# Hybrid convolution, pooling and gating mixer with routed experts and norms

A Trainium2 kernel in raw Bass, and a series of changes to it. Each change is traced through the code, then its result is given.

The kernel runs a token mixer over three token tiles, then a router, then experts applied in rounds of `C` gathered rows, then a final normalisation. SP streams weight chunks into the `raw` slots; ACT makes the high part in `w_hi`, the vector engine the remainder in `w_lo`, and PE sums three products per chunk in PSUM, with `raw_full`, `hi_ready`, `lo_ready` and `w_used` counting the chunks around the ring. GpSimd gathers token rows from `x1_dram` and scatters expert rows into `y_dram`, two rows per token. After `experts_done`, SP loads those rows into `yrows`, and the finish adds them to `ALPHA` times `tok`, normalises and stores. All order between engines comes from explicit semaphores.

## The inputs

The reference program's inputs, by name, type and shape:

~~~text
x_prompt: float32 [1, 256, 2048]
x_sample: float32 [8, 8, 2048]
state_conv: float32 [1, 8, 2, 768]
state_pool: float32 [1, 8, 15, 512]
w_in: float32 [1, 2048, 4352]
conv_w: float32 [1, 3, 768]
sgu_ln_g: float32 [1, 768]
sgu_ln_b: float32 [1, 768]
sgu_w: float32 [1, 6, 128, 128]
sgu_b: float32 [1, 6, 128]
pool_w: float32 [1, 4, 128, 128]
pool_scale: float32 [1, 512]
w_out: float32 [1, 2048, 2048]
ln1_g: float32 [1, 2048]
ln1_b: float32 [1, 2048]
router_group_w: float32 [1, 2048, 4]
router_group_b: float32 [1, 4]
router_expert_w: float32 [1, 2048, 16]
router_expert_b: float32 [1, 16]
expert_w_gate: float32 [1, 16, 2048, 512]
expert_w_up: float32 [1, 16, 2048, 512]
expert_w_down: float32 [1, 16, 512, 2048]
ln2_g: float32 [1, 2048]
ln2_b: float32 [1, 2048]
~~~

## The kernel

This version passes the check below. Parts that the changes do not touch are left out, as marked.

~~~python
import concourse.bass as bass
from concourse import mybir
FP32 = mybir.dt.float32
F32R = mybir.dt.float32r
INT32 = mybir.dt.int32
ALU = mybir.AluOpType
ACT = mybir.ActivationFunctionType
AXX = mybir.AxisListType.X
P = 128
ALPHA = 2 ** 0.25
EPS = 1e-5
class Tally:
    def __init__(self, sem):
        self.sem, self.value, self.base, self.per = sem, 0, 0, None
    def inc(self, instruction):
        instruction.then_inc(self.sem, 1)
        self.value = self.value + 1
        self.base += 1
        return self.value
    def enter(self, turn, per):
        self.start, self.per = self.base, per
        self.value = self.base + turn * per
    def leave(self, turns):
        assert self.base - self.start == self.per, (self.base - self.start, self.per)
        self.base = self.value = self.start + self.per * turns
def hybrid_trunk_kernel(nc, x_prompt, x_sample, state_conv, state_pool, w_in, conv_w, sgu_ln_g,
# ... lines 27 to 30 left out
    D = x_prompt.shape[2]
    SEQ = x_prompt.shape[1]
    NB, NT = x_sample.shape[0:2]
    NTOK = SEQ + NB * NT
    TILES = [(0, P), (P, P), (SEQ, NTOK - SEQ)]
    KT = D // P
    CONV = state_conv.shape[3]
    POOL = state_pool.shape[3]
    CHW = D - CONV - POOL
    CT, HT, PT = CONV // P, CHW // P, POOL // P
    PBUF = state_pool.shape[2]
    WINDOWS = (2, 4, 8, 16)
    NG, NE = rg_w.shape[2], re_w.shape[2]
    EG = NE // NG
    F = w_gate.shape[3]
    FT = F // P
    GW = 2 * P
    CK = 8
    CH = CK * GW
    RING = 3
    G_P, G_V, G_U, G_H, G_C, G_B, G_O = 0, 2, 5, 8, 11, 14, 17
    G_END = G_O + D // GW
    CHUNKS1 = 2 * G_END
    TB0 = 6
    uses = [f"x{i}{q}" for i in range(3) for q in range(4)]
    uses += ["par", "spool", "sconv"]
    uses += [f"pool{g}" for g in range(PT)] + ["pout0", "pout1", "ws0", "ws1", "wsb"]
    uses += [f"v{i}{q}" for i in range(3) for q in range(2)]
    uses += [f"mix{h}" for h in range(HT)] + ["z0", "z1"]
    USE = {name: n for n, name in enumerate(uses)}
    USE_O = len(uses)
    USE_R = USE_O + 2 * (G_END - G_O)
    uses = ["bias"] + [f"r{i}{q}" for i in range(3) for q in range(4)] + ["lgT", "lg", "pos"]
    USE.update({name: USE_R + n for n, name in enumerate(uses)})
    USE_E = USE_R + len(uses)
    C = 68
    ROUNDS = -(-NTOK // C)
    STEPS = ROUNDS * NE
    ECH = 12
    LEAD = 6
    BIG = 4096.0
    KB = 1024
    base = (nc.sbuf_base + 63) // 64 * 64
    def at(name, offset, shape, dt=FP32):
        return nc.alloc_sbuf_tensor_at(name, shape, dt, offset=base + offset, align_bytes=4)
    RAW0 = 0
    RING_HI = RAW0 + 6 * 8 * KB
    RING_LO = RING_HI + 24 * KB
    TOK0 = RING_LO + 24 * KB
    XA = TOK0 + 24 * KB
    XT_B = KT * NTOK * 4
    YT_HI0, YT_LO0 = XA + 2 * XT_B, XA + 3 * XT_B
    MISC = XA + 4 * XT_B
# ... lines 84 to 92 left out
    ROW = NTOK * 4
    T0 = RAW0 + 24 * KB
    ZW = 2 + SEQ + NB * (2 + NT)
    PW = PBUF + SEQ + NB * (PBUF + NT)
# ... lines 97 to 127 left out
    CO = MISC + PT * ROW
# ... lines 129 to 159 left out
    def little(name, shape, dt=FP32):
        n = 4
        for d in shape[1:]:
            n *= d
        t = at(name, small[0], shape, dt)
        small[0] += n
        assert small[0] <= CO
        return t
# ... lines 168 to 173 left out
    LG = NG + 1
# ... lines 175 to 191 left out
    ps = nc.alloc_psum_tensor("ps", [P, 8, 512], FP32)
    S = nc.alloc_semaphore
# ... lines 194 to 229 left out
    xg_zero = S("xg_zero")
    gathered, scattered = S("gathered"), S("scattered")
    silu_ready, a_ready = S("silu_ready"), S("a_ready")
    aT_full, aT_hi_ready, aT_lo_ready = S("aT_full"), S("aT_hi_ready"), S("aT_lo_ready")
    xg_hi_ready = S("xg_hi_ready")
    y_read, yout_free = S("y_read"), S("yout_free")
    result_row_ready = S("result_row_ready")
    experts_done = S("experts_done")
    fin_in = [[S(f"fin_in{i}{w}") for w in range(2)] for i in range(3)]
    ln2_in = S("ln2_in")
    fin_step, fin_std = S("fin_step"), S("fin_std")
    fin_alpha = S("fin_alpha")
    fin_pair, fin_first = S("fin_pair"), S("fin_first")
    fin_var, fin_scale = S("fin_var"), S("fin_scale")
    fin_norm, fin_gain = S("fin_norm"), S("fin_gain")
    fin_ready = [S(f"fin_ready{i}") for i in range(3)]
    y_out = S("y_out")
    x1_dram = nc.dram_tensor("x1_rows", (NTOK, D), FP32).ap()
    y_dram = nc.dram_tensor("result_rows_dram", (2 * NTOK, D), FP32).ap()
    def tb(n):
        return n % 2, n // 2 + 1
    def wait_read(eng, *names):
        for name in names:
            b, full = tb(USE[name])
            eng.wait_ge(tb_free[b], full)
    def wait_group_read(eng, g):
        eng.wait_ge(pair_free[g % 3], g // 3 + 1)
    win_v = w_in[0].rearrange("(p t) n -> p t n", t=KT)
    wout_v = w_out[0].rearrange("(j p) n -> p j n", p=P)
    COL_P, COL_V = 3 * CONV + 2 * CHW, 3 * CONV + CHW
    x_tiles = [x_prompt[0, 0:P, :], x_prompt[0, P:SEQ, :], x_sample.rearrange("b t d -> (b t) d")]
    HALF_O = (1, 0)
    def wait_alone(eng, sem, value, turns):
        eng.wait_ge(sem, value)
        eng.sem_inc(turns, 1)
    def small_inputs(sp):
        sp.dma_start(par_nat[0:3 * CT, :], conv_w[0].rearrange("k (j p) -> (k j) p", p=P))\
           .then_inc(par_in, 16)
        sp.dma_start(par_nat[3 * CT:3 * CT + PT, :], pool_scale[0].rearrange("(j p) -> j p", p=P))\
           .then_inc(par_in, 16)
        sp.dma_start(poolw[:, :, :], pool_w[0].rearrange("g c d -> c g d")).then_inc(par_in, 16)
        sp.dma_start(brow, sgu_b[0:1]).then_inc(par_in, 16)
        sp.dma_start(sconv_nat[:, :], state_conv[0].rearrange("b r c -> (b r) c")).then_inc(state_in, 16)
        sp.dma_start(spool_nat[:, :], state_pool[0].rearrange("b r c -> (b r) c")).then_inc(state_in, 16)
        sp.dma_start(ws_nat[:, :, :], sgu_w[0].rearrange("h t s -> t h s")).then_inc(sgu_in, 16)
        sp.wait_ge(pool_const, 5)
        for b in range(NB):
            sp.dma_start(wsb_nat[NT * b:NT * (b + 1), :, NT * b:NT * (b + 1)],
                          sgu_w[0][:, 0:NT, 0:NT].rearrange("h t s -> t h s")).then_inc(sgu_in, 16)
        sp.dma_start(sg_g[:, :], sgu_ln_g[0:1, :].to_broadcast([P, CHW])).then_inc(gb_in, 16)
        sp.dma_start(sg_b[:, :], sgu_ln_b[0:1, :].to_broadcast([P, CHW])).then_inc(gb_in, 16)
        sp.dma_start(new_pool_sample[0][:, 0:PBUF - NT, :], state_pool[0][:, NT:PBUF, :])\
           .then_inc(copy_out, 16)
    def sp_program(sp):
        def load_x(i):
            m = TILES[i][1]
            sp.dma_start(tok[0:m, i, :], x_tiles[i]).then_inc(x_in[i], 16)
        load_x(0)
        load_x(1)
# ... lines 289 to 308 left out
        def out_chunk(c, k, h, col):
            wait_alone(sp, lo_ready, c - RING + 1, sp_turns)
            sp.dma_start(raw[k][:, :].rearrange("p (t n) -> p t n", t=CK),
                         wout_v[:, CK * h:CK * h + CK, col]).then_inc(raw_full[k], 16)
# ... lines 313 to 319 left out
    def pool_program(pool):
        pool.memset(ident[:, :], 0.0).then_inc(pool_const, 1)
        pool.memset(ones[:, :], 1.0).then_inc(pool_const, 1)
        pool.iota(slots_i[:, :], [[1, P]], base=1, channel_multiplier=0).then_inc(pool_const, 1)
# ... lines 324 to 339 left out
    def group_products(pe, g, acts, halves, turn=0, turns_at=0, wait_half=None):
        hi, lo = acts
        pair = g % 3
        if g >= 3:
            pe.wait_ge(pair_free[pair], g // 3 + turn * (turns_at // 3))
        for n in range(2):
            if n and wait_half:
                pe.wait_ge(*wait_half)
            k = (2 * g + n) % 3
            pe.wait_ge(lo_ready, 2 * g + n + 1 + turn * (2 * turns_at))
            wh = w_hi[k][:, :].rearrange("p (t n) -> p t n", t=CK)
            wl = w_lo[k][:, :].rearrange("p (t n) -> p t n", t=CK)
            for t in range(CK):
                kt = CK * halves[n] + t
                for f in range(2):
                    out = ps[:, 2 * pair + f, 0:NTOK]
                    col = slice(P * f, P * (f + 1))
                    pe.matmul(out, wh[:, t, col], hi[:, kt, :], start=(n == 0 and t == 0), stop=False)
                    pe.matmul(out, wh[:, t, col], lo[:, kt, :], start=False, stop=False)
                    last = pe.matmul(out, wl[:, t, col], hi[:, kt, :], start=False,
                                     stop=(n == 1 and t == CK - 1))
            last.then_inc(w_used, 1)
    def pe_mixer(pe):
        def bank_of(n, add=0):
            b, full = tb(n)
            if n >= 2:
                pe.wait_ge(tb_free[b], full - 1 + add)
            return b, ps[:, TB0 + b, :]
        pe.wait_ge(pool_const, 6)
        for i, (t0, m) in enumerate(TILES):
            pe.wait_ge(x_in[i], 16)
            for q in range(4):
                b, bank = bank_of(USE[f"x{i}{q}"])
                for t in range(4):
                    last = pe.transpose(bank[:, P * t:P * t + m], tok[0:m, i, 4 * q + t::KT],
                                        ident[0:m, 0:m])
                last.then_inc(tb_full[b], 1)
        X, Y = (xT_hi, xT_lo), (yT_hi, yT_lo)
        wait_read(pe, "x22", "x23")
        group_products(pe, 0, X, (0, 1))
        group_products(pe, 1, X, (0, 1))
        pe.wait_ge(par_in, 16 * 4)
        b, bank = bank_of(USE["par"])
        n = 3 * CT + PT
        pe.transpose(bank[:, 0:n], par_nat[:, :], ident[0:n, 0:n]).then_inc(tb_full[b], 1)
        pe.wait_ge(state_in, 32)
        b, bank = bank_of(USE["spool"])
        for j in range(PT):
            last = pe.transpose(bank[:, P * j:P * j + NB * PBUF], spool_nat[:, P * j:P * (j + 1)],
                                ident[0:NB * PBUF, 0:NB * PBUF])
        last.then_inc(tb_full[b], 1)
        b, bank = bank_of(USE["sconv"])
        for j in range(CT):
            last = pe.transpose(bank[:, 2 * NB * j:2 * NB * (j + 1)], sconv_nat[:, P * j:P * (j + 1)],
                                ident[0:2 * NB, 0:2 * NB])
        last.then_inc(tb_full[b], 1)
        group_products(pe, 2, X, (0, 1))
# ... lines 397 to 433 left out
        for h in range(HT):
# ... lines 435 to 443 left out
            pe.matmul(out.rearrange("p (b t) -> p b t", b=NB), one,
                      brow[:, h:h + 1, 0:NT].to_broadcast([1, NB, NT]),
                      start=False, stop=True).then_inc(tb_full[b], 1)
        group_products(pe, 7, X, (0, 1))
        with pe.Fori(0, 3) as s:
# ... lines 449 to 481 left out
        out_tokens(7)
    def split_hi(act, c, turn=0, per=0):
        k = c % 3
        act.wait_ge(raw_full[k], 16 * (c // 3 + 1) + turn * (16 * per // 3))
        if c >= RING:
            act.wait_ge(w_used, c - RING + 1 + turn * per)
        act.activation(w_hi[k][:, :], raw[k][:, :], ACT.Copy).then_inc(hi_ready, 1)
    def split_lo(dve, c, turn=0, per=0):
        k = c % 3
        dve.wait_ge(hi_ready, c + 1 + turn * per)
        dve.tensor_tensor(w_lo[k][:, :], raw[k][:, :], w_hi[k][:, :].bitcast(FP32), ALU.subtract)\
           .then_inc(lo_ready, 1)
    def act_mixer(act):
        def copy_use(name, out, in_of):
            b, full = tb(USE[name])
            act.wait_ge(tb_full[b], full)
            act.activation(out, in_of(ps[:, TB0 + b, :]), ACT.Copy).then_inc(tb_free[b], 1)
        def copy_group(g, out):
            pair = g % 3
            act.wait_ge(w_used, 2 * g + 2)
            act.activation(out, ps[:, 2 * pair:2 * pair + 2, 0:NTOK], ACT.Copy)\
               .then_inc(pair_free[pair], 1)
        def y_hi(first, n):
            act.activation(yT_hi[:, first:first + n, :], tmp[:, 0:n, :], ACT.Copy).then_inc(yhi_ready, 1)
        for i, (t0, m) in enumerate(TILES):
            for q in range(4):
                if (i, q) == (1, 2):
                    split_hi(act, 0)
                b, full = tb(USE[f"x{i}{q}"])
                act.wait_ge(tb_full[b], full)
                act.activation(xT_hi[:, 4 * q:4 * q + 4, t0:t0 + m],
                               ps[:, TB0 + b, :].rearrange("p (t c) -> p t c", t=4)[:, :, 0:m],
                               ACT.Copy).then_inc(xhi_ready, 1)
        def sample_new(g2, width, hist):
            return g2.rearrange("p j (b t) -> p j b t", b=NB)[:, :, :, hist:hist + NT]
        for g in range(G_O + 1):
            if g > 0:
                split_hi(act, 2 * g)
            split_hi(act, 2 * g + 1)
            if g in (1, 2):
                k = g - 1
# ... lines 523 to 531 left out
                    out = pext[:, 2 * k + f, PBUF + SEQ:PW].rearrange("p (b t) -> p b t", b=NB)
                    last = act.activation(out[:, :, PBUF:PBUF + NT],
                                          ps[:, 2 * k + f, SEQ:NTOK].rearrange("p (b t) -> p b t", b=NB),
                                          ACT.Copy)
                    last.then_inc(pair_free[k] if f else act_step, 1)
            if g == 2:
                copy_use("par", parT[:, :], lambda bank: bank[:, 0:3 * CT + PT])
                for j in range(PT):
                    b, full = tb(USE["spool"])
                    act.wait_ge(tb_full[b], full)
                    out = pext[:, j, PBUF + SEQ:PW].rearrange("p (b t) -> p b t", b=NB)
                    act.activation(out[:, :, 0:PBUF],
                                   ps[:, TB0 + b, P * j:P * j + NB * PBUF].rearrange("p (b t) -> p b t", b=NB),
                                   ACT.Copy).then_inc(tb_free[b] if j == PT - 1 else act_step, 1)
                copy_use("sconv", zstate[:, :, :],
                         lambda bank: bank[:, 0:CT * 2 * NB].rearrange("p (j c) -> p j c", j=CT))
            if g == 3:
                wait_read(act, f"pool{PT - 2}", f"pool{PT - 1}")
# ... lines 550 to 589 left out
            if g == 17:
# ... lines 591 to 596 left out
                act.dma_start(new_conv_sample[0].rearrange("b r c -> (b r) c"), z_out[2:2 + 2 * NB, :])\
                   .then_inc(small_out, 16)
                act.dma_start(lng[:, :], ln1_g[0:1, :].to_broadcast([P, D])).then_inc(gb_in, 16)
                act.dma_start(lnb[:, :], ln1_b[0:1, :].to_broadcast([P, D])).then_inc(gb_in, 16)
                act.dma_start(rg_nat[:, :, :], rg_w[0].rearrange("(p t) n -> p t n", t=KT)).then_inc(rw_in, 16)
                act.dma_start(re_nat[:, :, :], re_w[0].rearrange("(p t) n -> p t n", t=KT)).then_inc(rw_in, 16)
                act.dma_start(rbias[:, 0:NG], rg_b[0:1, :]).then_inc(rw_in, 16)
                act.dma_start(rbias[:, NG:NG + NE], re_b[0:1, :]).then_inc(rw_in, 16)
        def copy_out_group(k, turn=0):
            g = G_O + k
            pair = g % 3
            act.wait_ge(w_used, 2 * g + 2 + 6 * turn)
            if k >= 3 or not isinstance(turn, int):
                b, full = tb(USE_O + 2 * k + 1)
                act.wait_ge(tb_full[b], full - 3 + 3 * turn)
            act.activation(mixT[k % 3][:, :, :], ps[:, 2 * pair:2 * pair + 2, 0:NTOK], ACT.Copy)\
               .then_inc(pair_free[pair], 1)
# ... lines 614 to 624 left out
    def dve_mixer(dve):
        steps = Tally(dve_step)
        def link(instruction):
            dve.wait_ge(dve_step, steps.inc(instruction))
        def y_lo(first, n, count):
            dve.wait_ge(yhi_ready, count)
            dve.tensor_tensor(yT_lo[:, first:first + n, :], tmp[:, 0:n, :],
                              yT_hi[:, first:first + n, :].bitcast(FP32), ALU.subtract)\
               .then_inc(ylo_ready, 1)
            dve.wait_ge(ylo_ready, count)
        def norm_scale():
            dve.tensor_scalar(vstd[:, :], vmv[:, :, 1], EPS, None, ALU.add).then_inc(var_ready, 1)
        link(dve.memset(pext[:, :, :], 0.0))
        link(dve.memset(vmv[:, :, :], 1.0))
        dve.wait_ge(pool_const, 9)
        link(dve.reciprocal(rcount[:, :], rcount[:, :]))
        for i, (t0, m) in enumerate(TILES):
            for q in range(4):
                if (i, q) == (1, 2):
                    split_lo(dve, 0)
                b, full = tb(USE[f"x{i}{q}"])
                dve.wait_ge(xhi_ready, 4 * i + q + 1)
                dve.tensor_tensor(xT_lo[:, 4 * q:4 * q + 4, t0:t0 + m],
                                  ps[:, TB0 + b, :].rearrange("p (t c) -> p t c", t=4)[:, :, 0:m],
                                  xT_hi[:, 4 * q:4 * q + 4, t0:t0 + m].bitcast(FP32), ALU.subtract)\
                   .then_inc(tb_free[b], 1)
        def samples(t, j, hist):
            return t[:, j, hist + SEQ:].rearrange("p (b t) -> p b t", b=NB)
        def new(t):
            return t[:, SEQ:NTOK].rearrange("p (b t) -> p b t", b=NB)
        for g in range(G_O + 2):
            if g > 0:
                split_lo(dve, 2 * g)
            split_lo(dve, 2 * g + 1)
            if g == 2:
                wait_read(dve, "spool")
                wait_group_read(dve, 1)
                wait_group_read(dve, 0)
                src, w = pext, 1
                for n, dst in enumerate((sum_a, sum_b, sum_a, sum_b)):
                    lo_ = 2 * w - 1
                    link(dve.tensor_tensor(dst[:, n:PT, lo_:PW], src[:, n:PT, lo_:PW],
                                           src[:, n:PT, lo_ - w:PW - w], ALU.add))
                    w *= 2
                    s_ = dst
# ... lines 670 to 686 left out
            if g == 3:
                wait_read(dve, "par")
                for j in range(PT):
                    b, full = tb(USE[f"pool{j}"])
# ... lines 691 to 695 left out
            if g == 6:
# ... lines 697 to 705 left out
                for i, (t0, m) in enumerate(TILES):
# ... lines 707 to 709 left out
                    dve.scalar_tensor_tensor(out=vtok[0:m, i, :], in0=vtok[0:m, i, :],
                                             scalar=vrstd[0:m, i:i + 1], in1=sg_b[0:m, :],
                                             op0=ALU.mult, op1=ALU.add).then_inc(vn_ready, 1)
            if g in (7, 8, 9):
                k, pair = g - 7, (g - 2) % 3
# ... lines 715 to 766 left out
        def residual(k, turn=0):
# ... lines 768 to 772 left out
            dve.scalar_tensor_tensor(out=tok[:, 0:2, col], in0=tok[:, 0:2, col], scalar=ALPHA,
                                     in1=ps[:, TB0 + b, :].rearrange("p (i c) -> p i c", i=2),
                                     op0=ALU.mult, op1=ALU.add).then_inc(tb_free[b], 1)
            b2, full2 = tb(n + 1)
            dve.wait_ge(tb_full[b2], full2 + 3 * turn)
# ... lines 778 to 804 left out
        residual(7)
        dve.wait_ge(dve_step, steps.value)
        for i, (t0, m) in enumerate(TILES):
            link(dve.bn_aggr(vmv[0:m, i, :], xstats[0:m, i, :, :].rearrange("p a b -> p (a b)")))
# ... lines 809 to 814 left out
    RAW_BASE = [0, 0, 0]
    for c in range(CHUNKS1):
        RAW_BASE[c % 3] += 1
    def raw_slot(j):
        k = (j + 3) % 6
        return k, RAW_BASE[k] if k < 3 else 0
    HALVES, HRING, HC = 2 * ECH, 2 * RING, CH // 2
    def half(ring, m):
        k = (2 * CHUNKS1 + m) % HRING
        return ring[k // 2][:, HC * (k % 2):HC * (k % 2 + 1)]
    def x_use(n, q):
        b, full = tb(USE_E + q)
        return b, full + 2 * n
    def each_expert(eng, r, step):
        with eng.Fori(0, NE - 1) as e:
            step(r * NE + e, e, False)
        step(r * NE + NE - 1, NE - 1, True)
    def each_round(eng, one_round):
        one_round(0)
        eng.wait_ge(facts_ready, 1)
        most = eng.value_load(fullest[0:1, 0:1], min_val=0, max_val=NTOK)
        with eng.If(most > C):
            with eng.Fori(1, ROUNDS) as r:
                with eng.If(most > r * C):
                    one_round(r)
    gate_v = w_gate[0].rearrange("e (p t) f -> p e t f", t=KT)
    up_v = w_up[0].rearrange("e (p t) f -> p e t f", t=KT)
    down_v = w_down[0].rearrange("e (j p) d -> p e j d", p=P)
    FH = F // 2
    def sp_expert(sp, n, e, first):
        one = bass.ds(e, 1)
        for j in range(ECH):
            k, base_ = raw_slot(j)
            if first and j == 3:
                sp.wait_ge(lo_ready, CHUNKS1)
            if first and j == 6:
                for i, (t0, m) in enumerate(TILES):
                    sp.wait_ge(x1_ready[i], 1)
                    sp.dma_start(x1_dram[t0:t0 + m, :], tok[0:m, i, :]).then_inc(x1_stored, 16)
            wait_alone(sp, lo_ready, CHUNKS1 - 10 + 2 * j + n * HALVES, sp_turns)
            if j < 4:
                dst, src = raw[k][:, :].rearrange("p (t f) -> p t f", t=4), gate_v[:, one, 4 * j:4 * j + 4, :]
            elif j < 8:
                h, t = (j - 4) // 2, 8 * (j % 2)
                dst = raw[k][:, :].rearrange("p (t f) -> p t f", t=8)
                src = up_v[:, one, t:t + 8, FH * h:FH * (h + 1)]
            else:
                dst, src = raw[k][:, :].rearrange("p (j d) -> p j d", j=1), down_v[:, one, j - 8:j - 7, :]
            sp.dma_start(dst, src.rearrange("p e t f -> p (e t) f")).then_inc(raw_full[k], 16)
    def sp_experts(sp):
        sp.wait_ge(ylo_ready, 7)
        sp.wait_ge(small_out, 16 * (4 + NB))
        sp_expert(sp, 0, 0, True)
        with sp.Fori(1, NE) as e:
            sp_expert(sp, e, e, False)
        sp.wait_ge(facts_ready, 1)
        most = sp.value_load(fullest[0:1, 0:1], min_val=0, max_val=NTOK)
        with sp.If(most > C):
            with sp.Fori(1, ROUNDS) as r:
                with sp.If(most > r * C):
                    with sp.Fori(0, NE) as e:
                        sp_expert(sp, r * NE + e, e, False)
    def sp_finish(sp):
        sp.dma_start(lng[:, :], ln2_g[0:1, :].to_broadcast([P, D])).then_inc(ln2_in, 16)
        sp.dma_start(lnb[:, :], ln2_b[0:1, :].to_broadcast([P, D])).then_inc(ln2_in, 16)
        sp.wait_ge(experts_done, 1)
        for i, (t0, m) in enumerate(TILES):
            for w in range(2):
                sp.dma_start(yrows[i][0:m, w, :], y_dram.rearrange("(t w) d -> t w d", w=2)[t0:t0 + m, w, :])\
                  .then_inc(fin_in[i][w], 16)
        y_tiles = [y_prompt[0, 0:P, :], y_prompt[0, P:SEQ, :], y_sample.rearrange("b t d -> (b t) d")]
        for i, (t0, m) in enumerate(TILES):
            sp.wait_ge(fin_ready[i], 1)
            sp.dma_start(y_tiles[i], tok[0:m, i, :]).then_inc(y_out, 16)
        sp.wait_ge(y_out, 16 * 3)
        sp.wait_ge(copy_out, 16)
        sp.wait_ge(small_out, 16 * (4 + NB))
    def pool_experts(pool):
# ... lines 893 to 910 left out
        for i in (0, 2):
            m = TILES[i][1]
            pool.wait_ge(xg_ready[i], 1)
            pool.tensor_tensor(tok[0:m, i, :], tok[0:m, i, :], lnb[0:m, :], ALU.add).then_inc(x1_ready[i], 1)
        pool.wait_ge(x1_stored, 16 * 3)
        def gather(n):
            wait_alone(pool, rows_ready, n + 1, pool_turns)
            pool.indirect_dma_start(
                out=xg[0:C, :], out_offset=None, in_=x1_dram,
                in_offset=bass.IndirectOffsetOnAxis(ap=gather_row[0:C, 0:1], axis=0),
                bounds_check=NTOK - 1, oob_is_err=False).then_inc(gathered, 16)
        def step(n, e, last):
            if not last:
                gather(n + 1)
            if not (isinstance(n, int) and n == 0):
                wait_alone(pool, scattered, 16 * n, pool_turns)
                pool.sem_inc(yout_free, 1)
            pool.tensor_copy(result_row[0:C, :], result_rows[0:C, bass.ds(n, 1)])\
                .then_inc(result_row_ready, 1)
            wait_alone(pool, result_row_ready, n + 1, pool_turns)
            wait_alone(pool, y_read, n + 2, pool_turns)
            pool.indirect_dma_start(
                out=y_dram, out_offset=bass.IndirectOffsetOnAxis(ap=result_row[0:C, 0:1], axis=0),
                in_=yout[0:C, :], in_offset=None,
                bounds_check=2 * NTOK - 1, oob_is_err=False).then_inc(scattered, 16)
            if last:
                wait_alone(pool, scattered, 16 * n + 16, pool_turns)
        def one_round(r):
            gather(r * NE)
            step(r * NE, 0, False)
            with pool.Fori(1, NE - 1) as e:
                step(r * NE + e, e, False)
            step(r * NE + NE - 1, NE - 1, True)
        each_round(pool, one_round)
        pool.sem_inc(experts_done, 1)
    def pool_finish(pool):
        pool.wait_ge(fin_alpha, 2)
        pool.wait_ge(fin_in[1][0], 16)
        pool.tensor_tensor(tok[:, 1, :], tok[:, 1, :], yrows[1][:, 0, :], ALU.add).then_inc(fin_first, 1)
        for w in range(2):
            pool.wait_ge(fin_in[2][w], 16)
        m = TILES[2][1]
        pool.tensor_tensor(yrows[2][0:m, 0, :], yrows[2][0:m, 0, :], yrows[2][0:m, 1, :], ALU.add)\
            .then_inc(fin_pair, 1)
        for i in range(2):
            pool.wait_ge(fin_gain, i + 1)
            pool.tensor_tensor(tok[:, i, :], tok[:, i, :], lnb[:, :], ALU.add).then_inc(fin_ready[i], 1)
    COUNTS = 5
    def pe_router(pe):
# ... lines 960 to 1008 left out
    GATE, UP, DOWN = 0, 1, 2
    HALF = (UP, GATE)
    def pe_experts(pe):
        def slots(n, e):
            pe.wait_ge(onehot_ready, n + 1)
            for i, (t0, m) in enumerate(TILES):
                fact = facts[0:m, i, e, :] if isinstance(e, int) else \
                    facts[0:m, i, bass.ds(e, 1), :].rearrange("p a b -> p (a b)")
                last = pe.matmul(ps[0:C, UP, 0:3], onehot[0:m, i, :], fact, start=(i == 0), stop=(i == 2))
            last.then_inc(slots_made, 1)
        def tokens(n, q):
            b, full = x_use(n, q)
            if q == 0:
                pe.wait_ge(gathered, 16 * n + 16)
            pe.wait_ge(tb_free[b], full - 1)
            for t in range(4):
                last = pe.transpose(ps[:, TB0 + b, C * t:C * (t + 1)], xg[0:C, 4 * q + t::KT],
                                    ident[0:C, 0:C])
            last.then_inc(tb_full[b], 1)
        def split_product(out, x, w, start, stop):
            pe.matmul(out, x[0], w[0], start=start, stop=False)
            pe.matmul(out, x[1], w[0], start=False, stop=False)
            return pe.matmul(out, x[0], w[1], start=False, stop=stop)
        def step(n, e, last_step):
            for m in range(HALVES):
# ... lines 1034 to 1080 left out
                if m in (17, 19, 21, 23) and not last_step:
                    tokens(n + 1, (m - 17) // 2)
        def one_round(r):
            n = r * NE
            slots(n, 0)
            for q in range(4):
                tokens(n, q)
            each_expert(pe, r, step)
        each_round(pe, one_round)
    def act_router(act):
# ... lines 1091 to 1097 left out
        act.sem_inc(bias_ready, 1)
        expert_hi(act, 0, 0)
        for i, (t0, m) in enumerate(TILES):
            for q in range(4):
                b, full = tb(USE[f"r{i}{q}"])
                act.wait_ge(tb_full[b], full)
                act.copy(x1T[:, 4 * q:4 * q + 4, t0:t0 + m],
                         ps[:, TB0 + b, :].rearrange("p (t c) -> p t c", t=4)[:, :, 0:m])\
                   .then_inc(tb_free[b], 1)
        for m in range(1, LEAD):
            expert_hi(act, 0, m)
        b, full = tb(USE["lgT"])
        act.wait_ge(tb_full[b], full)
        act.copy(lgT[:, 0:NTOK], ps[0:NG + NE, TB0 + b, 0:NTOK]).then_inc(tb_free[b], 1)
        act.wait_ge(tb_free[b], full)
        act.sem_inc(lgT_ready, 1)
        b, full = tb(USE["lg"])
        act.wait_ge(tb_full[b], full)
        act.copy(logits[:, :, :].rearrange("p i n -> p (i n)"), ps[:, TB0 + b, 0:3 * (NG + NE)])\
           .then_inc(tb_free[b], 1)
        act.wait_ge(tb_free[b], full)
        act.sem_inc(logits_ready, 1)
        act.wait_ge(gexp_in, 1)
        act.activation(expd[:, :, :], expd[:, :, :], ACT.Exp).then_inc(gexp_out, 1)
    def expert_hi(act, n, m):
        j, ahead = m // 2 % ECH, m // HALVES
        s, base_ = raw_slot(j)
        act.wait_ge(raw_full[s], 16 * (base_ + j // 6 + 1 + 2 * ahead) + n * 32)
        back = CHUNKS1 - RING + 1 + m // 2 if isinstance(n, int) and n == 0 and m < HRING else \
            CHUNKS1 + m + 1 - HRING
        act.wait_ge(w_used, back + n * HALVES)
        act.copy(half(w_hi, m), raw[s][:, HC * (m % 2):HC * (m % 2 + 1)]).then_inc(hi_ready, 1)
    def act_experts(act):
        act.sem_inc(y_read, 1)
        def tokens_hi(n, q):
            b, full = x_use(n, q)
            act.wait_ge(tb_full[b], full)
            act.copy(xgT_hi[:, 4 * q:4 * q + 4, :],
                           ps[:, TB0 + b, 0:4 * C].rearrange("p (t c) -> p t c", t=4))\
               .then_inc(xg_hi_ready, 1)
        def step(n, e, last_step):
# ... lines 1139 to 1155 left out
            last.then_inc(y_read, 1)
        def one_round(r):
            if not isinstance(r, int):
                for m in range(LEAD):
                    expert_hi(act, r * NE, m)
            for q in range(4):
                tokens_hi(r * NE, q)
            each_expert(act, r, step)
        each_round(act, one_round)
    def act_finish(act):
        for i, (t0, m) in enumerate(TILES):
            act.mul(tok[0:m, i, :], tok[0:m, i, :], ALPHA).then_inc(fin_alpha, 1)
        for i in range(3):
            act.wait_ge(fin_var, i + 1)
            act.activation(vrstd[:, i:i + 1], vstd[:, i:i + 1], ACT.Sqrt).then_inc(fin_std, 1)
            if i < 2:
                act.wait_ge(fin_scale, i + 1)
                act.activation(tok[:, i, :], tok[:, i, :], ACT.Identity, bias=norm_bias[:, i:i + 1],
                               scale=vrstd[:, i:i + 1]).then_inc(fin_norm, 1)
    def dve_router(dve, steps, link):
        for i in (0, 2):
            m = TILES[i][1]
            dve.tensor_scalar(tok[0:m, i, :], tok[0:m, i, :], vmv[0:m, i, 0:1], vrstd[0:m, i:i + 1],
                              ALU.subtract, ALU.mult).then_inc(t_ready[i], 1)
        dve.wait_ge(gb_in, 64)
        expert_lo(dve, 0, 0)
        for i, (t0, m) in enumerate(TILES):
            dve.wait_ge(t_ready[i], 1)
            b, full = tb(USE[f"r{i}3"])
            dve.wait_ge(tb_full[b], full)
            dve.tensor_tensor(tok[0:m, i, :], tok[0:m, i, :], lng[0:m, :], ALU.mult)\
               .then_inc(xg_ready[i], 1)
        dve.wait_ge(xg_ready[1], 1)
        dve.tensor_tensor(tok[:, 1, :], tok[:, 1, :], lnb[:, :], ALU.add).then_inc(x1_ready[1], 1)
        for m in range(1, LEAD):
            expert_lo(dve, 0, m)
        def tt(out, a, b, op):
            link(dve.tensor_tensor(out, a, b, op))
        dve.wait_ge(logits_ready, 1)
        rows4 = logits[:, :, :].rearrange("p i (g j) -> p (i g) j", j=4)
        expd4 = expd[:, :, :].rearrange("p i (g j) -> p (i g) j", j=4)
        link(dve.tensor_reduce(most_of[:, :], rows4, AXX, ALU.max))
        dve.tensor_tensor(expd4, rows4, most_of[:, :].unsqueeze(2).to_broadcast([P, 3 * LG, 4]),
                          ALU.subtract).then_inc(gexp_in, 1)
        dve.wait_ge(pool_const, 16)
        SH = [P, 3 * LG, 4, 4]
# ... lines 1202 to 1209 left out
        def by(t):
            return t.rearrange("p i (g j) -> p i g j", g=NG)
# ... lines 1212 to 1232 left out
        dve.scalar_tensor_tensor(
            out=rank[:, :, 0:NE], in0=ps[:, TB0 + b, 0:3 * NE].rearrange("p (i e) -> p i e", i=3),
            scalar=1.0, in1=mask[:, :, :], op0=ALU.add, op1=ALU.mult).then_inc(tb_free[b], 1)
        dve.wait_ge(tb_free[b], full)
    def dve_more_rounds(dve, steps, link):
        for r in range(1, ROUNDS):
            link(dve.tensor_scalar(rank[:, :, NE * r:NE * (r + 1)], rank[:, :, 0:NE],
                                   -float(C * r), None, ALU.add))
        dve.wait_ge(counted, 1)
        link(dve.tensor_reduce(count_max[:, :], ps[:, COUNTS, 0:NE], AXX, ALU.max))
        link(dve.tensor_copy(fullest[:, 0:1], count_max[:, :]))
        dve.sem_inc(facts_ready, 1)
    def expert_lo(dve, n, m):
        s, _ = raw_slot(m // 2 % ECH)
        dve.wait_ge(hi_ready, CHUNKS1 + m + 1 + n * HALVES)
        dve.tensor_tensor(half(w_lo, m), raw[s][:, HC * (m % 2):HC * (m % 2 + 1)],
                          half(w_hi, m).bitcast(FP32), ALU.subtract).then_inc(lo_ready, 1)
    def dve_experts(dve, steps, link):
        def place(n):
            dve.tensor_tensor(onehot[:, :, :], slots[:, 0:C].unsqueeze(1).to_broadcast([P, 3, C]),
                              rank[:, :, bass.ds(n, 1)].to_broadcast([P, 3, C]), ALU.is_equal)\
               .then_inc(onehot_ready, 1)
        def rows(n):
            dve.wait_ge(slots_made, n + 1)
            dve.tensor_scalar(gather_row[0:C, :], ps[0:C, UP, 0:1], BIG, None, ALU.add)
            dve.tensor_scalar(result_rows[0:C, bass.ds(n, 1)], ps[0:C, UP, 1:2], BIG, None, ALU.add)
            dve.tensor_copy(gates[0:C, bass.ds(n, 1)], ps[0:C, UP, 2:3]).then_inc(rows_ready, 1)
        def tokens_lo(n, q):
            b, full = x_use(n, q)
            dve.wait_ge(xg_hi_ready, 4 * n + q + 1)
            dve.tensor_tensor(xgT_lo[:, 4 * q:4 * q + 4, :],
                              ps[:, TB0 + b, 0:4 * C].rearrange("p (t c) -> p t c", t=4),
                              xgT_hi[:, 4 * q:4 * q + 4, :].bitcast(FP32), ALU.subtract)\
               .then_inc(tb_free[b], 1)
# ... lines 1267 to 1292 left out
        def one_round(r):
            n = r * NE
            place(n)
            rows(n)
            if isinstance(r, int):
                dve_more_rounds(dve, steps, link)
            if not isinstance(r, int):
                for m in range(LEAD):
                    expert_lo(dve, n, m)
            for q in range(4):
                tokens_lo(n, q)
            each_expert(dve, r, step)
        each_round(dve, one_round)
    def dve_finish(dve):
        steps = Tally(fin_step)
        def link(instruction):
            dve.wait_ge(fin_step, steps.inc(instruction))
        def add_first(i):
            m = TILES[i][1]
            dve.wait_ge(fin_alpha, i + 1)
            if i == 1:
                dve.wait_ge(fin_first, 1)
                return
            if i == 0:
                dve.wait_ge(fin_in[i][0], 16)
            else:
                dve.wait_ge(fin_pair, 1)
            link(dve.tensor_tensor(tok[0:m, i, :], tok[0:m, i, :], yrows[i][0:m, 0, :], ALU.add))
        dve.wait_ge(ln2_in, 32)
        add_first(0)
        for i, (t0, m) in enumerate(TILES):
            x = tok[0:m, i, :]
            if i < 2:
                dve.wait_ge(fin_in[i][1], 16)
                link(dve.tensor_tensor(x, x, yrows[i][:, 1, :], ALU.add))
            for q in range(4):
                steps.inc(dve.bn_stats(xstats[0:m, i, q, :], tok[0:m, i, 512 * q:512 * (q + 1)]))
            if i >= 1:
                dve.wait_ge(fin_norm, i)
                dve.tensor_tensor(tok[:, i - 1, :], tok[:, i - 1, :], lng[:, :], ALU.mult)\
                   .then_inc(fin_gain, 1)
            dve.wait_ge(fin_step, steps.value)
            link(dve.bn_aggr(vmv[0:m, i, :], xstats[0:m, i, 0:4, :].rearrange("p a b -> p (a b)")))
            dve.tensor_scalar(vstd[:, i:i + 1], vmv[:, i, 1:2], EPS, None, ALU.add).then_inc(fin_var, 1)
            if i < 2:
                add_first(i + 1)
            else:
                link(dve.scalar_tensor_tensor(out=x, in0=x, scalar=vmv[0:m, i, 0:1], in1=lng[0:m, :],
                                              op0=ALU.subtract, op1=ALU.mult))
            dve.wait_ge(fin_std, i + 1)
# ... lines 1343 to 1347 left out
            else:
                dve.scalar_tensor_tensor(out=x, in0=x, scalar=vrstd[0:m, i:i + 1], in1=lnb[0:m, :],
                                         op0=ALU.mult, op1=ALU.add).then_inc(fin_ready[i], 1)
    with nc.Block() as block:
        @block.sync
        def _(sp):
            sp_program(sp)
            sp_experts(sp)
            sp_finish(sp)
        @block.gpsimd
        def _(pool):
            pool_program(pool)
            pool_experts(pool)
            pool_finish(pool)
        @block.scalar
        def _(act):
            act_mixer(act)
            act_router(act)
            act_experts(act)
            act_finish(act)
        @block.tensor
        def _(pe):
            pe_mixer(pe)
            pe_router(pe)
            pe_experts(pe)
        @block.vector
        def _(dve):
            steps, link = dve_mixer(dve)
            dve_router(dve, steps, link)
            dve_experts(dve, steps, link)
            dve_finish(dve)
_INS = ["x_prompt", "x_sample", "state_conv", "state_pool", "w_in", "conv_w", "sgu_ln_g", "sgu_ln_b",
# ... lines 1380 to 1382 left out
def kernel(**inputs):
# ... lines 1384 to 1389 left out
    for name in _INS:
        a = np.ascontiguousarray(inputs[name])
        arrays[f"in_{name}"] = a
        args.append(nc.dram_tensor(f"in_{name}", a.shape, mb.dt.from_np(a.dtype),
# ... lines 1394 to 1401 left out
    for i, shape in enumerate(outs):
        args.append(nc.dram_tensor(f"out_{i}", shape, mb.dt.float32, kind="ExternalOutput").ap())
# ... lines 1404 to 1407 left out
~~~

## The check

Each version is built for the chip and then run in the instruction-level simulator with its race detector on. The run must end, and the outputs must be finite and agree with the reference within bounds. A version can fail by a data race (a PSUM bank conflict among them), a semaphore race, a deadlock, NaN or inf, wrong values, a read of memory that it has not written, or a refusal by the build. The simulator fills memory that was never written with NaN and refuses most reads of bytes that still belong to an earlier tile.

## Change 1, to the kernel above

~~~diff
--- before.py
+++ after.py
@@ -63,7 +63,7 @@
     uses = ["bias"] + [f"r{i}{q}" for i in range(3) for q in range(4)] + ["lgT", "lg", "pos"]
     USE.update({name: USE_R + n for n, name in enumerate(uses)})
     USE_E = USE_R + len(uses)
-    C = 68
+    C = 64
     ROUNDS = -(-NTOK // C)
     STEPS = ROUNDS * NE
     ECH = 12
@@ -238,8 +238,7 @@
     fin_in = [[S(f"fin_in{i}{w}") for w in range(2)] for i in range(3)]
     ln2_in = S("ln2_in")
     fin_step, fin_std = S("fin_step"), S("fin_std")
-    fin_alpha = S("fin_alpha")
-    fin_pair, fin_first = S("fin_pair"), S("fin_first")
+    fin_pair = S("fin_pair")
     fin_var, fin_scale = S("fin_var"), S("fin_scale")
     fin_norm, fin_gain = S("fin_norm"), S("fin_gain")
     fin_ready = [S(f"fin_ready{i}") for i in range(3)]
@@ -833,10 +832,9 @@
         one_round(0)
         eng.wait_ge(facts_ready, 1)
         most = eng.value_load(fullest[0:1, 0:1], min_val=0, max_val=NTOK)
-        with eng.If(most > C):
-            with eng.Fori(1, ROUNDS) as r:
-                with eng.If(most > r * C):
-                    one_round(r)
+        with eng.Fori(1, ROUNDS) as r:
+            with eng.If(most > r * C):
+                one_round(r)
     gate_v = w_gate[0].rearrange("e (p t) f -> p e t f", t=KT)
     up_v = w_up[0].rearrange("e (p t) f -> p e t f", t=KT)
     down_v = w_down[0].rearrange("e (j p) d -> p e j d", p=P)
@@ -869,11 +867,10 @@
             sp_expert(sp, e, e, False)
         sp.wait_ge(facts_ready, 1)
         most = sp.value_load(fullest[0:1, 0:1], min_val=0, max_val=NTOK)
-        with sp.If(most > C):
-            with sp.Fori(1, ROUNDS) as r:
-                with sp.If(most > r * C):
-                    with sp.Fori(0, NE) as e:
-                        sp_expert(sp, r * NE + e, e, False)
+        with sp.Fori(1, ROUNDS) as r:
+            with sp.If(most > r * C):
+                with sp.Fori(0, NE) as e:
+                    sp_expert(sp, r * NE + e, e, False)
     def sp_finish(sp):
         sp.dma_start(lng[:, :], ln2_g[0:1, :].to_broadcast([P, D])).then_inc(ln2_in, 16)
         sp.dma_start(lnb[:, :], ln2_b[0:1, :].to_broadcast([P, D])).then_inc(ln2_in, 16)
@@ -944,9 +941,6 @@
         each_round(pool, one_round)
         pool.sem_inc(experts_done, 1)
     def pool_finish(pool):
-        pool.wait_ge(fin_alpha, 2)
-        pool.wait_ge(fin_in[1][0], 16)
-        pool.tensor_tensor(tok[:, 1, :], tok[:, 1, :], yrows[1][:, 0, :], ALU.add).then_inc(fin_first, 1)
         for w in range(2):
             pool.wait_ge(fin_in[2][w], 16)
         m = TILES[2][1]
@@ -1163,8 +1157,6 @@
             each_expert(act, r, step)
         each_round(act, one_round)
     def act_finish(act):
-        for i, (t0, m) in enumerate(TILES):
-            act.mul(tok[0:m, i, :], tok[0:m, i, :], ALPHA).then_inc(fin_alpha, 1)
         for i in range(3):
             act.wait_ge(fin_var, i + 1)
             act.activation(vrstd[:, i:i + 1], vstd[:, i:i + 1], ACT.Sqrt).then_inc(fin_std, 1)
@@ -1309,15 +1301,12 @@
             dve.wait_ge(fin_step, steps.inc(instruction))
         def add_first(i):
             m = TILES[i][1]
-            dve.wait_ge(fin_alpha, i + 1)
-            if i == 1:
-                dve.wait_ge(fin_first, 1)
-                return
-            if i == 0:
+            if i < 2:
                 dve.wait_ge(fin_in[i][0], 16)
             else:
                 dve.wait_ge(fin_pair, 1)
-            link(dve.tensor_tensor(tok[0:m, i, :], tok[0:m, i, :], yrows[i][0:m, 0, :], ALU.add))
+            link(dve.scalar_tensor_tensor(out=tok[0:m, i, :], in0=tok[0:m, i, :], scalar=ALPHA,
+                                          in1=yrows[i][0:m, 0, :], op0=ALU.mult, op1=ALU.add))
         dve.wait_ge(ln2_in, 32)
         add_first(0)
         for i, (t0, m) in enumerate(TILES):
@@ -1325,12 +1314,12 @@
             if i < 2:
                 dve.wait_ge(fin_in[i][1], 16)
                 link(dve.tensor_tensor(x, x, yrows[i][:, 1, :], ALU.add))
-            for q in range(4):
-                steps.inc(dve.bn_stats(xstats[0:m, i, q, :], tok[0:m, i, 512 * q:512 * (q + 1)]))
-            if i >= 1:
+            if 1 <= i:
                 dve.wait_ge(fin_norm, i)
                 dve.tensor_tensor(tok[:, i - 1, :], tok[:, i - 1, :], lng[:, :], ALU.mult)\
                    .then_inc(fin_gain, 1)
+            for q in range(4):
+                steps.inc(dve.bn_stats(xstats[0:m, i, q, :], tok[0:m, i, 512 * q:512 * (q + 1)]))
             dve.wait_ge(fin_step, steps.value)
             link(dve.bn_aggr(vmv[0:m, i, :], xstats[0:m, i, 0:4, :].rearrange("p a b -> p (a b)")))
             dve.tensor_scalar(vstd[:, i:i + 1], vmv[:, i, 1:2], EPS, None, ALU.add).then_inc(fin_var, 1)
~~~

The change lowers `C` to 64, drops the outer `If`, folds the `ALPHA` scaling into `add_first` on the vector engine in place of the `act_finish` and `pool_finish` work, and moves `bn_stats` later. Two things are to be checked: whether `add_first` reads `tok` only after its earlier writers finish without `fin_alpha`, and whether `fin_norm` reaches `i` without needing the `bn_stats` now behind that wait.

The last writers of `tok` before the finish are the `lnb` additions, by the vector engine on tile 1 and by GpSimd on tiles 0 and 2, each raising `x1_ready[i]`. SP waits for each of the three before it stores that tile of `tok` to `x1_dram`. GpSimd passes `pool.wait_ge(x1_stored, 16 * 3)` before any gather and raises `experts_done` after its rounds; SP issues the `yrows` loads behind `sp.wait_ge(experts_done, 1)`. So `fin_in[i][0]` at 16 covers those writes and the store's reads. Tile 2 waits for `fin_pair`, raised after both `fin_in[2]` loads. The order holds without `fin_alpha`.

For `fin_norm` to reach `i`, ACT needs `fin_var` and `fin_scale` at `i`. The vector engine raises `fin_var` to `i` in its trip `i - 1`, and `fin_scale`, which no other engine's finish raises, in the lines left out of that trip. The four moved `bn_stats` raise only `fin_step` and write tile `i` of `xstats`, which `bn_aggr` reads behind `dve.wait_ge(fin_step, steps.value)`. Neither count that ACT needs depends on them, so the wait is still met.

With `most` at or below `C`, `most > r * C` is false for every `r` from 1, so the outer test was redundant. `C` also sets `ROUNDS` and the shift by `C * r` in `dve_more_rounds`, so ranks past 64 still fall in a later round.

Verdict: it passes the check.

Result: the version passed the check.

## Change 2, to the kernel above

~~~diff
--- before.py
+++ after.py
@@ -932,7 +932,7 @@
             pool.indirect_dma_start(
                 out=y_dram, out_offset=bass.IndirectOffsetOnAxis(ap=result_row[0:C, 0:1], axis=0),
                 in_=yout[0:C, :], in_offset=None,
-                bounds_check=2 * NTOK - 1, oob_is_err=False).then_inc(scattered, 16)
+                bounds_check=2 * NTOK - 1, oob_is_err=False, compute_op=ALU.add).then_inc(scattered, 16)
             if last:
                 wait_alone(pool, scattered, 16 * n + 16, pool_turns)
         def one_round(r):
~~~

The change makes the indirect scatter of `yout` into `y_dram` add to the destination rows where it formerly replaced them. Two things are to be checked: whether every row of `y_dram` that a scatter addresses holds zero before its first accumulation, and whether each such row receives one contribution only, with successive scatters kept apart by `scattered`.

`y_dram` comes from `nc.dram_tensor("result_rows_dram", (2 * NTOK, D), FP32)`, which names a shape and a type and gives no contents. The rows are stored by GpSimd's scatter. In its plain form the scatter replaces each row, so what the row held earlier reaches no reader. The diff adds `compute_op=ALU.add` and no store of zeros beside it. The Trainium skill's page on DMA says that an accumulate reads its destination and writes it later, so a row's first contribution now has the unwritten bytes as its other addend.

For the second place, `wait_alone(pool, scattered, 16 * n, pool_turns)` holds scatter `n` until the earlier ones have landed, and the rows are laid out `(t w) d`, one per token and choice. Scatters stay apart, but that cannot help the first addend.

The check fills unwritten memory with NaN, and NaN plus an expert row is NaN. After `experts_done`, SP's load into `yrows[0]` reads 128 rows of `y_dram` that are NaN throughout. On a chip the stale HBM bytes would enter the sums.

Verdict: it produces NaN or inf.

Result: the version produced NaN or inf.

~~~text
NonfiniteError: result_rows_dram has 262144 nan elements, 100%
~~~

## Change 3, on top of change 1

This one passes the check and is taken as given; later changes start from it.

~~~diff
--- before.py
+++ after.py
@@ -63,7 +63,7 @@
     uses = ["bias"] + [f"r{i}{q}" for i in range(3) for q in range(4)] + ["lgT", "lg", "pos"]
     USE.update({name: USE_R + n for n, name in enumerate(uses)})
     USE_E = USE_R + len(uses)
-    C = 64
+    C = 80
     ROUNDS = -(-NTOK // C)
     STEPS = ROUNDS * NE
     ECH = 12
@@ -373,14 +373,14 @@
                     last = pe.transpose(bank[:, P * t:P * t + m], tok[0:m, i, 4 * q + t::KT],
                                         ident[0:m, 0:m])
                 last.then_inc(tb_full[b], 1)
+        pe.wait_ge(par_in, 16 * 4)
+        b, bank = bank_of(USE["par"])
+        n = 3 * CT + PT
+        pe.transpose(bank[:, 0:n], par_nat[:, :], ident[0:n, 0:n]).then_inc(tb_full[b], 1)
         X, Y = (xT_hi, xT_lo), (yT_hi, yT_lo)
         wait_read(pe, "x22", "x23")
         group_products(pe, 0, X, (0, 1))
         group_products(pe, 1, X, (0, 1))
-        pe.wait_ge(par_in, 16 * 4)
-        b, bank = bank_of(USE["par"])
-        n = 3 * CT + PT
-        pe.transpose(bank[:, 0:n], par_nat[:, :], ident[0:n, 0:n]).then_inc(tb_full[b], 1)
         pe.wait_ge(state_in, 32)
         b, bank = bank_of(USE["spool"])
         for j in range(PT):
@@ -503,14 +503,16 @@
         def y_hi(first, n):
             act.activation(yT_hi[:, first:first + n, :], tmp[:, 0:n, :], ACT.Copy).then_inc(yhi_ready, 1)
         for i, (t0, m) in enumerate(TILES):
+            if i == 2:
+                split_hi(act, 0)
             for q in range(4):
-                if (i, q) == (1, 2):
-                    split_hi(act, 0)
                 b, full = tb(USE[f"x{i}{q}"])
                 act.wait_ge(tb_full[b], full)
                 act.activation(xT_hi[:, 4 * q:4 * q + 4, t0:t0 + m],
                                ps[:, TB0 + b, :].rearrange("p (t c) -> p t c", t=4)[:, :, 0:m],
                                ACT.Copy).then_inc(xhi_ready, 1)
+        n = 3 * CT + PT
+        copy_use("par", parT[:, :], lambda bank: bank[:, 0:n])
         def sample_new(g2, width, hist):
             return g2.rearrange("p j (b t) -> p j b t", b=NB)[:, :, :, hist:hist + NT]
         for g in range(G_O + 1):
@@ -534,7 +536,6 @@
                                           ACT.Copy)
                     last.then_inc(pair_free[k] if f else act_step, 1)
             if g == 2:
-                copy_use("par", parT[:, :], lambda bank: bank[:, 0:3 * CT + PT])
                 for j in range(PT):
                     b, full = tb(USE["spool"])
                     act.wait_ge(tb_full[b], full)
@@ -638,9 +639,9 @@
         dve.wait_ge(pool_const, 9)
         link(dve.reciprocal(rcount[:, :], rcount[:, :]))
         for i, (t0, m) in enumerate(TILES):
+            if i == 2:
+                split_lo(dve, 0)
             for q in range(4):
-                if (i, q) == (1, 2):
-                    split_lo(dve, 0)
                 b, full = tb(USE[f"x{i}{q}"])
                 dve.wait_ge(xhi_ready, 4 * i + q + 1)
                 dve.tensor_tensor(xT_lo[:, 4 * q:4 * q + 4, t0:t0 + m],
@@ -849,6 +850,8 @@
                 for i, (t0, m) in enumerate(TILES):
                     sp.wait_ge(x1_ready[i], 1)
                     sp.dma_start(x1_dram[t0:t0 + m, :], tok[0:m, i, :]).then_inc(x1_stored, 16)
+                sp.dma_start(lng[:, :], ln2_g[0:1, :].to_broadcast([P, D])).then_inc(ln2_in, 16)
+                sp.dma_start(lnb[:, :], ln2_b[0:1, :].to_broadcast([P, D])).then_inc(ln2_in, 16)
             wait_alone(sp, lo_ready, CHUNKS1 - 10 + 2 * j + n * HALVES, sp_turns)
             if j < 4:
                 dst, src = raw[k][:, :].rearrange("p (t f) -> p t f", t=4), gate_v[:, one, 4 * j:4 * j + 4, :]
@@ -872,8 +875,6 @@
                 with sp.Fori(0, NE) as e:
                     sp_expert(sp, r * NE + e, e, False)
     def sp_finish(sp):
-        sp.dma_start(lng[:, :], ln2_g[0:1, :].to_broadcast([P, D])).then_inc(ln2_in, 16)
-        sp.dma_start(lnb[:, :], ln2_b[0:1, :].to_broadcast([P, D])).then_inc(ln2_in, 16)
         sp.wait_ge(experts_done, 1)
         for i, (t0, m) in enumerate(TILES):
             for w in range(2):
@@ -1098,7 +1099,7 @@
                 act.copy(x1T[:, 4 * q:4 * q + 4, t0:t0 + m],
                          ps[:, TB0 + b, :].rearrange("p (t c) -> p t c", t=4)[:, :, 0:m])\
                    .then_inc(tb_free[b], 1)
-        for m in range(1, LEAD):
+        for m in range(1, 4):
             expert_hi(act, 0, m)
         b, full = tb(USE["lgT"])
         act.wait_ge(tb_full[b], full)
@@ -1113,6 +1114,8 @@
         act.sem_inc(logits_ready, 1)
         act.wait_ge(gexp_in, 1)
         act.activation(expd[:, :, :], expd[:, :, :], ACT.Exp).then_inc(gexp_out, 1)
+        for m in range(4, LEAD):
+            expert_hi(act, 0, m)
     def expert_hi(act, n, m):
         j, ahead = m // 2 % ECH, m // HALVES
         s, base_ = raw_slot(j)
@@ -1179,8 +1182,7 @@
                .then_inc(xg_ready[i], 1)
         dve.wait_ge(xg_ready[1], 1)
         dve.tensor_tensor(tok[:, 1, :], tok[:, 1, :], lnb[:, :], ALU.add).then_inc(x1_ready[1], 1)
-        for m in range(1, LEAD):
-            expert_lo(dve, 0, m)
+        expert_lo(dve, 0, 1)
         def tt(out, a, b, op):
             link(dve.tensor_tensor(out, a, b, op))
         dve.wait_ge(logits_ready, 1)
@@ -1288,6 +1290,8 @@
             rows(n)
             if isinstance(r, int):
                 dve_more_rounds(dve, steps, link)
+                for m in range(2, LEAD):
+                    expert_lo(dve, 0, m)
             if not isinstance(r, int):
                 for m in range(LEAD):
                     expert_lo(dve, n, m)
~~~

## Change 4, on top of change 3

~~~diff
--- before.py
+++ after.py
@@ -653,8 +653,7 @@
         def new(t):
             return t[:, SEQ:NTOK].rearrange("p (b t) -> p b t", b=NB)
         for g in range(G_O + 2):
-            if g > 0:
-                split_lo(dve, 2 * g)
+            split_lo(dve, 2 * g)
             split_lo(dve, 2 * g + 1)
             if g == 2:
                 wait_read(dve, "spool")
~~~

The change makes the group loop in `dve_mixer` call `split_lo(dve, 2 * g)` at `g` equal to 0 as well, while the call under `if i == 2` stays. Two things are to be checked: whether `lo_ready` counts exactly the chunks that `group_products` and the loads take it to count, and whether `raw[0]` still holds chunk 0 at every `split_lo(dve, 0)`.

Each `split_lo` call raises `lo_ready` by one, and `group_products` waits for `2 * g + n + 1`: it takes 1 to mean chunk 0 and 2 to mean chunk 1. The vector engine now calls `split_lo(dve, 0)` under `if i == 2` and again at `g` equal to 0, ahead of `split_lo(dve, 1)`. `lo_ready` reaches 2 with only chunk 0 split, so PE may read `w_lo[1]` before it is written. That fault needs the increment of the second call, and that call already goes wrong in its own read.

The mixer's ring uses three `raw` slots, by `k = c % 3`, so chunk 3 follows chunk 0 into `raw[0]`, taking `raw_full[0]` from 16 to 32. The ring's rule, as `out_chunk` writes it, is `wait_alone(sp, lo_ready, c - RING + 1, sp_turns)`, which is 1 for chunk 3. The first call supplies that 1, and SP may reload `raw[0]` while the vector engine works through tile 2's four subtractions.

The second call waits only for `hi_ready` at 1, which goes back to `raw_full[0]` at 16. No wait orders its read of `raw[0]` against the write of chunk 3: a data race.

Verdict: it fails with a data race.

Result: the version failed with a data race.

~~~text
RaceCondition: Single-core race (core 0)
READ(raw0_49) without proper synchronization with prior op WRITE(raw0_49) that updates raw_full0 to 32, but this READ only waited on raw_full0 >= 16. The prior op is SDMA packets on HWDGE queue of SP (qSPDynamicHW) engines 0,1,2,3,4,5,6,7,8,9,10,11,12,13,14,15 (#24 on engine 0).
Prior Instruction I-182 :  SP DMACopy wait:S[lo_ready]>=1 out=[dt.float32@raw0_49_set:[[2048, 128], [256, 8], [1, 256]]] in=[dt.float32@in_w_in_set+38912:[[69632, 128], [4352, 8], [1, 256]]] queue=qSPDynamicHW mode=Copy oob_is_err=True cce_op=AluOpType.bypass single_packet=False ant_dge_precooked=True  update:S[raw_full0]+=16
[cut]
~~~
